# A change to a kernel

A Trainium2 kernel in raw Bass. Each change is traced through the code before it is run; then its result is given, and at the end why.

## The inputs

From the reference program:

~~~python
D_MODEL = 2048
BATCH = 1
SEQ = 256
DEPTH = 1
ATT_HEADS = 16
ATT_KV_HEADS = 2
ATT_HEAD_DIM = 64
ATT_WIDTH = ATT_HEADS * ATT_HEAD_DIM
ATT_KV_WIDTH = ATT_KV_HEADS * ATT_HEAD_DIM
WINDOW = 128
ATT_BLOCK = 128
ROPE_DIM = ATT_HEAD_DIM // 4
ROPE_THETA = 500000.0
M_HEADS = 4
M_QK_DIM = 128
M_V_DIM = 256
M_QK_WIDTH = M_HEADS * M_QK_DIM
M_WIDTH = M_HEADS * M_V_DIM
M_CHUNK = 64
CONV_WIDTH = 4
D_FF = 5632
NORM_EPS = 1e-6
NEG_INF = -1e30
N_MOD = 9
PROJ_SIZES = (ATT_WIDTH, ATT_KV_WIDTH, ATT_KV_WIDTH,
              2 * M_QK_WIDTH, M_WIDTH,
              M_HEADS, M_HEADS, M_WIDTH,
              2 * D_MODEL)
PROJ_OUT = sum(PROJ_SIZES)
kernel_name = "hybrid_swa_mlstm_macaron_adaln"
_drawn_inputs = setup_inputs
def setup_inputs(seed: int = 0) -> dict:
    key = jax.random.key(seed)
    ks = jax.random.split(key, 24)
    f32 = jnp.float32
    D = D_MODEL
    def nrm(k, shape, scale):
        return jax.random.normal(k, shape, f32) * scale
    x = nrm(ks[0], (BATCH, SEQ, D), 1.0)
    c = nrm(ks[1], (BATCH, D), 1.0)
    offset = jax.random.randint(ks[2], (BATCH, 1), 0, 4096, dtype=jnp.int32)
    positions = (offset + jnp.arange(SEQ, dtype=jnp.int32)[None, :]).astype(jnp.int32)
    return {
        'x': x,
        'c': c,
        'positions': positions,
        'w_ada': nrm(ks[3], (DEPTH, D, N_MOD * D), 0.5 * D ** -0.5),
        'b_ada': nrm(ks[4], (DEPTH, N_MOD * D), 0.02),
        'norm1_g': 1.0 + nrm(ks[5], (DEPTH, D), 0.02),
        'ffn1_w_in': nrm(ks[6], (DEPTH, D, 2 * D_FF), D ** -0.5),
        'ffn1_w_out': nrm(ks[7], (DEPTH, D_FF, D), D_FF ** -0.5),
        'norm2_g': 1.0 + nrm(ks[8], (DEPTH, D), 0.02),
        'w_in': nrm(ks[9], (DEPTH, D, PROJ_OUT), D ** -0.5),
        'conv_w': nrm(ks[10], (DEPTH, CONV_WIDTH, 2 * M_QK_WIDTH), CONV_WIDTH ** -0.5),
        'conv_b': nrm(ks[11], (DEPTH, 2 * M_QK_WIDTH), 0.02),
        'b_igate': nrm(ks[12], (DEPTH, M_HEADS), 0.1),
        'b_fgate': jnp.linspace(3.0, 6.0, M_HEADS, dtype=f32)[None, :] + nrm(ks[13], (DEPTH, M_HEADS), 0.1),
        'sinks': nrm(ks[14], (DEPTH, ATT_HEADS), 1.0),
        'mlstm_norm_g': 1.0 + nrm(ks[15], (DEPTH, M_WIDTH), 0.02),
        'w_att_up': nrm(ks[16], (DEPTH, ATT_WIDTH, D), ATT_WIDTH ** -0.5),
        'w_mlstm_up': nrm(ks[17], (DEPTH, M_WIDTH, D), M_WIDTH ** -0.5),
        'w_out': nrm(ks[18], (DEPTH, D, D), D ** -0.5),
        'norm3_g': 1.0 + nrm(ks[19], (DEPTH, D), 0.02),
        'ffn2_w_in': nrm(ks[20], (DEPTH, D, 2 * D_FF), D ** -0.5),
        'ffn2_w_out': nrm(ks[21], (DEPTH, D_FF, D), D_FF ** -0.5),
        'final_g': 1.0 + nrm(ks[22], (D,), 0.02),
    }
def setup_inputs(seed=0):
    import zlib
    import numpy as np
    out = dict(_drawn_inputs(seed))
    spreads = {}
    factors = {'b_ada': 3.692,
     'norm1_g': 8.0,
     'norm2_g': 8.0,
     'conv_b': 200.0,
     'b_igate': 200.0,
     'sinks': 64.0,
     'mlstm_norm_g': 173.365,
     'norm3_g': 24.266,
     'final_g': 22.374,
     'conv_w': 4.383}
    for name, (base, spread) in spreads.items():
        noise = np.random.default_rng([zlib.crc32(name.encode()), seed]).standard_normal(out[name].shape)
        drawn = base * np.exp(spread * noise) if base else spread * noise
        out[name] = __import__('jax').numpy.asarray(drawn.astype(out[name].dtype))
    for name, factor in factors.items():
        out[name] = (out[name] * factor).astype(out[name].dtype)
    return out
~~~

## The kernel

This version passes the check below. Parts that the changes do not touch are left out, as marked.

~~~python
from contextlib import ExitStack
import numpy as np
import concourse.bass as bass
from concourse import mybir
F32 = mybir.dt.float32
F32R = mybir.dt.float32r
I32 = mybir.dt.int32
ALU = mybir.AluOpType
ACT = mybir.ActivationFunctionType
AX = mybir.AxisListType
P = 128
NC = 512
# ... lines 13 to 19 left out
TWO_PI_A = 6.28125
# ... lines 21 to 26 left out
def build(nc, x, c, positions, w_ada, b_ada, norm1_g, ffn1_w_in, ffn1_w_out, norm2_g, w_in,
          conv_w, conv_b, b_igate, b_fgate, sinks, mlstm_norm_g, w_att_up, w_mlstm_up, w_out,
          norm3_g, ffn2_w_in, ffn2_w_out, final_g, out):
    T, D = x.shape[1], x.shape[2]
    TT = T // P
    KD = D // P
    FF = ffn1_w_out.shape[1]
    HQ = sinks.shape[1]
    ATT = w_att_up.shape[1]
    HD = ATT // HQ
    MH = b_igate.shape[1]
    MW = w_mlstm_up.shape[1]
    MV = MW // MH
    MQK2 = conv_w.shape[2]
    DK = MQK2 // (2 * MH)
# ... lines 42 to 46 left out
    OM = OV + KVW
    OMV = OM + MQK2
# ... lines 49 to 51 left out
    OG = OO + MW
# ... lines 53 to 82 left out
    for name, (kind, first) in ADA.items():
# ... lines 84 to 89 left out
        return next(k for k, (first, n) in enumerate(flush_at) if first <= half_row < first + n)
    def ada_tile(name, i, j):
        kind, first = ADA[name]
# ... lines 93 to 99 left out
    GROUPS_AT = {3: (0, 1, 2), 4: (3,), 5: (4,), 6: (5,), 7: (6, 7)}
    FIRST_AT = {0: (0, 1), 1: (2,), 2: (3,), 8: (4, 5), 9: (6,), 10: (7,)}
# ... lines 102 to 107 left out
    SH1, SC1, GT1, SH2, SC2, GT2, SH3, SC3, GT3 = range(9)
    with ExitStack() as ctx:
# ... lines 110 to 113 left out
        def sem(name):
            return ctx.enter_context(nc.semaphore(name))
# ... lines 116 to 120 left out
        act_hi = sb("act_hi", [P, KD, T], F32R)
        act_lo = sb("act_lo", [P, KD, T], F32R)
# ... lines 123 to 138 left out
        (buf_a, buf_b), (k_t, xpad, rope_t), (par_in, bada_in) = shared(
            [("buf_a", [P, TT, NC], F32), ("buf_b", [P, TT, NC], F32)],
            [("k_t", [HD, KV, T], F32), ("xpad", [P, 2, CONV - 1 + T], F32),
             ("rope_t", [P, 4, (HQ + KV) * HALF], F32)],
            [("par_in", [P, P], F32), ("bada_in", [P, 2, P], F32)])
        ident = sb("ident", [P, P])
        ones = sb("ones", [P, P])
        tri = sb("tri", [P, P])
        mask = sb("mask", [P, 2 * P])
        dg = sb("dg", [P, TT, P])
# ... lines 149 to 151 left out
        mod = sb("mod", [P, 9 * KD])
# ... lines 153 to 155 left out
        gain = sb("gain", [P, KD])
        st = sb("st", [P, 8, 2])
# ... lines 158 to 168 left out
        proj = sb("proj", [P, TT, OG])
# ... lines 170 to 174 left out
        pr = psum("pr", [P, NC])
        params_in = sem("params_in")
        rows_in = sem("rows_in")
        x_in = sem("x_in")
# ... lines 179 to 197 left out
        gt_diag = sem("gt_diag")
        gt_mm = sem("gt_mm")
        gt_ok = sem("gt_ok")
        h_ok = sem("h_ok")
        ss_ok = sem("ss_ok")
# ... lines 203 to 208 stand in the diff
        xt_lo = sem("xt_lo")
        dve_step = sem("dve_step")
        act_step = sem("act_step")
        proj_ok = sem("proj_ok")
        rope_ang = sem("rope_ang")
# ... lines 214 to 226 left out
        o_ok = sem("o_ok")
# ... lines 228 to 248 left out
        m_num = sem("m_num")
# ... lines 250 to 258 left out
        for name, src, n in (("g1", norm1_g.rearrange("a (k p) -> (a k) p", p=P), KD),
                             ("g2", norm2_g.rearrange("a (k p) -> (a k) p", p=P), KD),
                             ("g3", norm3_g.rearrange("a (k p) -> (a k) p", p=P), KD),
                             ("conv_w", conv_w.rearrange("a j (k p) -> (a j k) p", p=P), CONV * MQK2 // P),
                             ("conv_b", conv_b.rearrange("a (k p) -> (a k) p", p=P), MQK2 // P),
                             ("c", c.rearrange("a (k p) -> (a k) p", p=P), KD),
# ... lines 265 to 289 left out
        def _(sp):
            for src, n, row in par_rows:
                sp.dma_start(par_in[row:row + n, :], src).then_inc(params_in, 16)
            sp.dma_start(bada_in[:, 0, :], bada_rows[0:P, :]).then_inc(params_in, 16)
            sp.dma_start(bada_in[0:NB - P, 1, :], bada_rows[P:NB, :]).then_inc(params_in, 16)
            def load_ada(name, i, j):
                what = ada_tile(name, i, j)
                if what is None:
                    return
                tile, half_row, kt = what
                if not (isinstance(tile, int) and tile < ADA_RING):
                    sp.wait_ge(ada_done, tile - (ADA_RING - 1))
                sp.dma_start(ada_w[:, j % ADA_RING, :],
                             wada[:, bass.ds(kt, 1), ROW[half_row] * ADA_W:(ROW[half_row] + 1) * ADA_W])\
                    .then_inc(ada_in[j % ADA_RING], 16)
            def load(ph, i, j, src, kn, w=NC):
                cidx = ph.c0 + ph.per * i + j
                if not (isinstance(cidx, int) and cidx < RING):
                    sp.wait_ge(unit_used, 2 * (cidx - (RING - 1)))
                sp.dma_start(raw[:, j % RING, 0:kn, 0:w], src).then_inc(raw_in[j % RING], 16)
            def ffn_chunk(name, i, g, pos, j):
                src = w_ffn_in[int(name[3])][:, (j % 4) * 4:(j % 4) * 4 + 4, bass.ds(g * NC + (j // 4) * FF, NC)]
# ... lines 312 to 314 left out
            sp.dma_start(sink_row[:, :], sinks.broadcast_to([P, HQ])).then_inc(rows_in, 16)
            sp.dma_start(gb_row[:, 0, :], b_igate.broadcast_to([P, MH])).then_inc(rows_in, 16)
            sp.dma_start(gb_row[:, 1, :], b_fgate.broadcast_to([P, MH])).then_inc(rows_in, 16)
            sp.dma_start(h[:, :, :], x_tok).then_inc(x_in, 16)
# ... lines 319 to 322 left out
            def load_ffn(f):
                g0 = 0
                for p, ng in enumerate(PARTS):
                    name = f"ffn{f}_in{p}"
                    def ffn_in(i, first, name=name, g0=g0):
                        for j in range(8):
# ... lines 329 to 335 left out
                            if name in ADA:
                                load_ada(name, i, j)
                    over(sp, ng, ffn_in)
                    name = f"ffn{f}_out{p}"
                    def ffn_out(b, first, name=name, g0=g0, ng=ng):
                        for j in range(4):
                            src = w_ffn_out[f][:, g0 * 4 + j * ng:g0 * 4 + (j + 1) * ng, bass.ds(b * NC, NC)]
                            load(plan[name], b, j, src, ng)
                            if name in ADA:
                                load_ada(name, b, j)
                    over(sp, 4, ffn_out)
                    g0 += ng
            load_ffn(1)
            def proj_pair(name, col0):
                def body(i, first):
                    for j in range(8):
                        src = w_in_k[:, (j % 4) * 4:(j % 4) * 4 + 4,
                                     bass.ds(i * (2 * NC) + (col0 + (j // 4) * NC), NC)]
                        load(plan[name], i, j, src, 4)
                        if name in ADA:
                            load_ada(name, i, j)
                over(sp, 4, body)
            proj_pair("proj", 0)
            for j in range(4):
                load(plan["rest"], 0, j, w_in_k[:, j * 4:j * 4 + 4, 8 * NC:OG], 4, REST_W)
            proj_pair("gates", OG)
            def up(i, first):
                for j in range(4):
                    w = w_att_k if j < 2 else w_m_k
# ... lines 365 to 375 stand in the diff
                    load(plan["wout"], i, j, w_out_k[:, j * 4:j * 4 + 4, bass.ds(i * NC, NC)], 4)
                    load_ada("wout", i, j)
            over(sp, 4, wout)
            sp.wait_ge(nat_ok, plan["up"].nat0 + 4)
            sp.dma_start(fin_row[:, :], final_g.rearrange("(a d) -> a d", a=1).broadcast_to([P, D]))\
                .then_inc(fin_in, 16)
            load_ffn(2)
            for q in range(4):
                sp.wait_ge(fin_ok, q + 1)
                cols = slice((q % 2) * (D // 2), (q % 2 + 1) * (D // 2))
                sp.dma_start(out_tok[:, q // 2, cols], h[:, q // 2, cols]).then_inc(stored, 16)
            sp.wait_ge(stored, 64)
        @block.gpsimd
        def _(pool):
            pool.memset(ident[:, :], 0.0)
            pool.memset(ones[:, :], 1.0)
# ... lines 392 to 394 left out
            pool.affine_select(out=ident[:, :], in_=ident[:, :], compare_op=ALU.not_equal, fill=1.0,
# ... lines 396 to 411 left out
        def _(pe):
            def unit(ph, i, j, half, k0, n, a_hi, a_lo, bank, start, stop, w=NC):
                u = 2 * (ph.c0 + ph.per * i + j) + half
                pe.wait_ge(lo_done, u + 1)
                for kk in range(n):
                    w_hi = hi[:, (2 * j + half) % 4, kk, 0:w]
                    w_lo = lo[:, j % RING, 2 * half + kk, 0:w]
                    for tt in range(TT):
# ... lines 420 to 423 left out
                        mm = pe.matmul(ps, a_lo[:, k0 + kk, tok], w_hi, start=False,
                                       stop=stop and kk == n - 1)
                mm.then_inc(unit_used, 1)
            def transposes(nb):
                pe.wait_ge(nat_ok, nb + 1)
                for b in (0, 1):
                    for ft in (0, 1):
                        for tt in range(TT):
                            mm = pe.transpose(px[:, b, ft * T + tt * P:ft * T + (tt + 1) * P],
                                              buf_b[:, tt, (2 * b + ft) * P:(2 * b + ft + 1) * P], ident[:, :])
                    mm.then_inc(nat_tr, 1)
            def flush(half_row):
# ... lines 436 to 440 left out
                if first > 2 * GT1 + 1:
                    pe.wait_ge(gt_ok, 8 if first > 14 else 4)
                for s in range(8 * halves):
                    mm = pe.matmul(pm[:, s:s + 1], ada_acc[:, (first + s // 8) % 2, (s % 8) * P:(s % 8 + 1) * P],
                                   ones[:, 0:1], start=True, stop=True)
                mm.then_inc(flushed, 1)
            def gate_rows(n):
                pe.wait_ge(gt_diag, n + 1)
                for q in range(4):
                    if q >= 2:
                        pe.wait_ge(gt_ok, 4 * n + q - 1)
                    pe.matmul((pr, pm)[q % 2][:, :], ones[:, :], gt_row[:, q * NC:(q + 1) * NC],
                              start=True, stop=True).then_inc(gt_mm, 1)
            def in_body(ph, i, first, nat, turn_group=None, g0=0, step=None):
# ... lines 455 to 459 left out
                for n_, (j, half, k0, n) in enumerate(units(8, 4)):
                    if n_ == 8:
# ... lines 462 to 465 left out
                        elif first and ph.b0 > 0:
# ... lines 467 to 469 left out
                    if turn_group and n_ < 8:
                        pe.wait_ge(xt_lo, g0 + n_ + 1)
                    unit(ph, i, j, half, k0 % KD, n, act_hi, act_lo, pa if n_ < 8 else pb, n_ % 8 == 0, n_ % 8 == 7)
                    if turn_group and n_ < 6:
                        turn_group(n_ + 2)
            def out_phase(ph, kn, nat_last, gate=None):
                for b in range(4):
# ... lines 477 to 479 left out
                    pe.wait_ge(free, use0 + b // 2)
                    for j, half, k0, n in units(4, kn):
                        if b == 0 and k0 < 4 * (kn - 1) < k0 + n + 1 or (b == 0 and k0 == 4 * (kn - 1)):
                            pe.wait_ge(nat_lo, 2 * (nat_last + 1))
                        unit(ph, b, j, half, k0, n, hid_hi, hid_lo, bank, (j, half) == (0, 0),
# ... lines 485 to 505 stand in the diff
                for n_ in range(16):
                    j, half = FIRST_CHUNKS[n_ // 2], n_ % 2
                    g = 2 * (j % 4) + half
                    if n_ == 8:
                        flush(2)
# ... lines 511 to 513 left out
                    pe.wait_ge(xt_lo, g + 1)
                    unit(ph, 0, n_ // 2, half, 2 * g, 2, act_hi, act_lo, pa if j < 4 else pb, g == 0, g == 7)
                    if n_ in (0, 1, 8, 9):
                        norm_group(0, (2, 3, 6, 7)[n_ % 8 + 2 * (n_ // 8)])
            def ffn(f):
                for p, ng in enumerate(PARTS):
# ... lines 520 to 528 left out
                    def body(i, first):
# ... lines 530 to 532 left out
                        in_body(ph, i, first, True, turn_group=(lambda g: norm_group(n, g)) if first and p == 0 else None,
                                g0=(0, 8, 24)[n])
# ... lines 535 to 552 left out
            def proj_step(n_):
                if n_ == 6:
                    pe.wait_ge(rope_ok, 1)
                    for g in range(KV):
                        for tt in range(TT):
                            mm = pe.transpose(pr[0:HD, g * T + tt * P:g * T + (tt + 1) * P],
                                              proj[:, tt, OK + g * HD:OK + (g + 1) * HD], ident[:, :])
                    mm.then_inc(kt_mm, 1)
                if n_ in (5, 7, 9, 11):
# ... lines 562 to 566 left out
                    for qk in (0, 1):
                        for tt in range(TT):
                            cs = OM + qk * (MQK2 // 2) + hd * DK
                            mm = pe.transpose(px[:, hd % 2, qk * T + tt * P:qk * T + (tt + 1) * P],
                                              proj[:, tt, cs:cs + DK], ident[:, :])
                    mm.then_inc(m_tr, 1)
# ... lines 573 to 578 left out
            for n_, (j, half, k0, n) in enumerate(units(4, 4)):
# ... lines 580 to 586 left out
                if n_ == 7:
                    pe.wait_ge(g_diag, 1)
                    pe.wait_ge(kt_ok, 1)
                    for tt in range(TT):
                        mm = pe.matmul((pr, pm)[tt][:, :], ones[:, :], dgm[:, tt, :, :].rearrange("p a b -> p (a b)"),
                                       start=True, stop=True)
                    mm.then_inc(g_row, 1)
            def q_turn(n):
                pe.wait_ge(q_in, n + 1)
                for tt in range(TT):
                    mm = pe.transpose(px[:, 0, tt * P:(tt + 1) * P], q_st[:, tt, :], ident[:, :])
                mm.then_inc(q_mm, 1)
            def scores(n):
                pe.wait_ge(q_ok, n + 1)
                if not (isinstance(n, int) and n == 0):
                    pe.wait_ge(o_ok, n)
                for hh in (0, 1):
                    pe.matmul(pm[:, hh * P:(hh + 1) * P], q_t[:, hh, 0:P], k_g[:, 0:P], start=True, stop=True)
                    mm = pe.matmul(pr[:, hh * T:(hh + 1) * T], q_t[:, hh, P:T], k_g[:, :], start=True, stop=True)
                mm.then_inc(sc_mm, 1)
            def p_turn(n):
                pe.wait_ge(p_ok, n + 1)
                for hh in (0, 1):
                    for b in range(3):
                        mm = pe.transpose(px[:, hh, b * P:(b + 1) * P], s_sb[:, hh, b * P:(b + 1) * P], ident[:, :])
                mm.then_inc(pt_mm, 1)
            def values(n, g):
                pe.wait_ge(pt_ok, n + 1)
                for hh in (0, 1):
                    v0, v1 = (proj[:, tt, bass.ds(g * HD + OV, HD)] for tt in range(TT))
                    pe.matmul(pm[:, hh * HD:(hh + 1) * HD], p_t[:, hh, 0, :], v0, start=True, stop=True)
                    dst = pm[:, (2 + hh) * HD:(3 + hh) * HD]
                    pe.matmul(dst, p_t[:, hh, 1, :], v0, start=True, stop=False)
                    mm = pe.matmul(dst, p_t[:, hh, 2, :], v1, start=False, stop=True)
                mm.then_inc(o_mm, 1)
            def heads_step(i, n_):
                g = i // 2
                if n_ == 0:
                    pe.wait_ge(m_pad, MH)
# ... lines 626 to 634 left out
                if n_ == 4:
                    pe.wait_ge(m_a, i + 1)
                    pe.wait_ge(mx_ok, 2 * i + 1)
                    for b in range(3):
                        mm = pe.transpose(pr[:, b * P:(b + 1) * P], w_sb[:, b * P:(b + 1) * P], ident[:, :])
                    mm.then_inc(m_at, 1)
# ... lines 641 to 645 left out
                if n_ == 8:
                    pe.wait_ge(m_atok, i + 1)
                    v0, v1 = (proj[:, tt, bass.ds(i * MV + OMV, MV)] for tt in range(TT))
                    pe.matmul(pr[:, 0:MV], a_t[:, 0, :], v0, start=True, stop=True)
                    pe.matmul(pr[:, MV:2 * MV], a_t[:, 1, :], v0, start=True, stop=False)
                    pe.matmul(pr[:, MV:2 * MV], a_t[:, 2, :], v1, start=False, stop=True).then_inc(m_num, 1)
# ... lines 652 to 657 left out
                    values(2 * i + 1, g)
            over(pe, 4, lambda i, first: in_body(plan["gates"], i, first, False, step=lambda n_: heads_step(i, n_)))
            ph = plan["up"]
            def out_group(g):
                if g == 4:
                    pe.wait_ge(m_out, MH)
# ... lines 664 to 670 stand in the diff
                    out_group(1)
                for n_, (j, half, k0, n) in enumerate(units(4, 4)):
                    if n_ == 0:
                        pe.wait_ge(pa_free, ph.a0 + i)
                    if n_ == 4:
                        if not first:
                            transposes(ph.nat0 + i - 1)
                        pe.wait_ge(pb_free, ph.b0 + i)
                    if first:
                        pe.wait_ge(xt_lo, 16 + n_ + 1)
                    unit(ph, i, j, half, k0, n, act_hi, act_lo, pa if n_ < 4 else pb, n_ % 4 == 0, n_ % 4 == 3)
                    if first and n_ < 6:
                        out_group(n_ + 2)
            over(pe, 4, up)
# ... lines 685 to 688 left out
        def _(act):
            steps = [0]
            def link(ins):
                steps[0] += 1
                ins.then_inc(act_step, 1)
                act.wait_ge(act_step, steps[0])
# ... lines 695 to 722 left out
            def squares(h_blocks, b):
                act.wait_ge(h_ok, h_blocks)
                for tt in range(TT):
                    ins = act.activation(buf_b[:, tt, :], h[:, tt, b * NC:(b + 1) * NC], ACT.Square,
                                         accum_out=ss4[:, tt, b:b + 1])
                ins.then_inc(ss_ok, 1)
            def out_phase(ph, kn, nat_last, gate=None, scale=1.0, sq=None):
                for b in range(4):
                    for n_, (j, half, k0, n) in enumerate(units(4, kn)):
# ... lines 732 to 734 left out
                        if b == 1 and n_ == 3 and gate is not None:
                            for q in range(4):
                                act.wait_ge(gt_mm, 4 * gate + q + 1)
                                act.activation(gt_row[:, q * NC:(q + 1) * NC], (pr, pm)[q % 2][:, :],
                                               ACT.Copy, scale=scale).then_inc(gt_ok, 1)
                        if b > 0 and n_ == 5 and sq is not None:
                            squares(sq + b, b - 1)
            def turn_affine(g, count, scale, bias):
                act.wait_ge(xt_mm, count + 1)
                if count >= 2:
                    act.wait_ge(xt_lo, count - 1)
                if scale is None:
                    act.copy(buf_a[:, g % 2, :], px[:, g % 2, :]).then_inc(xt_f, 1)
                    return
                for k in (0, 1):
                    kt = 2 * g + k
# ... lines 751 to 769 stand in the diff
                    act.wait_ge(unit_used, 2 * (k.c0 + k.per * i) + (12 if first else 8))
                    if not (isinstance(i, int) and k.nat0 + i == 0):
                        act.wait_ge(nat_ok, k.nat0 + i)
                    act.activation(buf_a[:, :, :], pa[:, :, :], ACT.Silu).then_inc(pa_free, 1)
                return run
            def ffn(f, mid):
                for p, ng in enumerate(PARTS):
# ... lines 777 to 780 left out
                    out_phase(plan[name], ng, ph.nat0 + ng - 1,
                              gate={"ffn1_out0": 0, "ffn2_out0": 2}.get(name), scale=0.5,
                              sq=(8 if f == 1 else 24) if p == 2 else None)
            act.wait_ge(par_ok, 1)
            act.activation(cond[:, :], par[:, PAR["c"]:PAR["c"] + KD], ACT.Silu).then_inc(cond_ok, 1)
            act.wait_ge(rope_ang, 1)
            act.activation(ang[:, 6:8, :, :], ang[:, 4:6, :, :], ACT.Sin).then_inc(trig_ok, 1)
            act.wait_ge(x_in, 16)
            act.wait_ge(bada_ok, 1)
            for b in range(3):
                for tt in range(TT):
                    ins = act.activation(buf_b[:, tt, :], h[:, tt, b * NC:(b + 1) * NC], ACT.Square,
                                         accum_out=ss4[:, tt, b:b + 1])
                link(ins)
            for tt in range(TT):
                ins = act.activation(buf_b[:, tt, :], h[:, tt, 3 * NC:], ACT.Square, accum_out=ss4[:, tt, 3:4])
            ins.then_inc(ss_ok, 4)
# ... lines 798 to 809 left out
            def proj_step(n_):
                if n_ == 9:
                    act.wait_ge(kt_mm, 1)
                    act.copy(k_t[:, :, :], pr[0:HD, :].rearrange("p (g t) -> p g t", g=KV)).then_inc(kt_ok, 1)
# ... lines 814 to 824 left out
            for n_, (j, half, k0, n) in enumerate(units(4, 4)):
# ... lines 826 to 832 left out
                if n_ == 5:
                    act.wait_ge(m_conv, MH)
                    for hd in range(MH):
                        for qk in (0, 1):
                            cb = PAR["conv_b"] + qk * MH + hd
                            dst = m_cols(hd, qk)
                            ins = act.activation(dst, dst, ACT.Silu, bias=par[:, cb:cb + 1])
                    ins.then_inc(m_qk, 1)
            act.wait_ge(g_row, 1)
            act.copy(r_row[:, :, 0:P], pr[:, :].rearrange("p (a t) -> p a t", a=MH))
            act.copy(r_row[:, :, P:T], pm[:, :].rearrange("p (a t) -> p a t", a=MH)).then_inc(g_rowok, 1)
            gp = plan["gates"]
            def rest_evac(n_):
# ... lines 846 to 848 left out
                act.copy(proj[:, :, 8 * NC:OG], pa[:, :, 0:REST_W]).then_inc(pa_free, 1)
            def pair_in(n):
# ... lines 851 to 853 left out
                act.copy(q_st[:, :, :], proj[:, :, bass.ds(n * (2 * HD), 2 * HD)]).then_inc(q_in, 1)
            def pair_q(n, g):
# ... lines 856 to 858 left out
                act.copy(q_t[:, 1, :], px[HD:2 * HD, 0, 0:T]).then_inc(q_ok, 1)
            def pair_exp(n):
                act.wait_ge(mx_ok, n + 1)
                act.activation(m_st[:, 6, :], m_st[:, 5, :], ACT.Exp)
                for hh in (0, 1):
                    for b, cols in ((0, slice(0, P)), (1, slice(P, 3 * P))):
                        o = 2 * b + hh
                        ins = act.activation(s_sb[:, hh, cols], s_sb[:, hh, cols], ACT.Exp,
                                             bias=m_st[:, 4, o:o + 1], accum_out=m_st[:, 7, o:o + 1])
                ins.then_inc(p_ok, 1)
# ... lines 869 to 872 left out
            def heads_step(i, n_):
                if n_ == 0:
                    pair_in(2 * i)
                    act.wait_ge(m_qk, 1)
                    for qk in (0, 1):
                        src = proj[:, :, bass.ds(i * DK + (OM + qk * (MQK2 // 2)), DK)]
                        ins = act.copy(mq_t[:, qk, :].rearrange("p (t c) -> p t c", t=TT), src)
                    ins.then_inc(m_q, 1)
# ... lines 881 to 891 left out
                if n_ == 7:
                    act.wait_ge(m_at, i + 1)
                    act.copy(a_t[:, :, :], pr[:, 0:3 * P].rearrange("p (b t) -> p b t", b=3)).then_inc(m_atok, 1)
# ... lines 895 to 898 left out
                if n_ == 12:
                    act.wait_ge(m_h, i + 1)
                    for tt in range(TT):
                        ins = act.activation((w_sb, s_sb[:, 0, :])[tt][:, 0:MV], proj[:, tt, bass.ds(i * MV + OMV, MV)],
                                             ACT.Square, accum_out=h_sq[:, 0, tt, bass.ds(i, 1)])
                    ins.then_inc(m_ss, 1)
# ... lines 905 to 912 left out
            ph = plan["up"]
            def m_group(g):
                turn_affine(g, 16 + g, lambda k: par[:, PAR["mg"] + k - 8:PAR["mg"] + k - 7], lambda k: 0.0)
            def up(i, first):
                for n_, (j, half, k0, n) in enumerate(units(4, 4)):
                    split(ph, i, j, half, n)
                    if first and n_ == 2:
                        act.wait_ge(m_var, 1)
                        act.activation(h_sq[:, 2, :, :], h_sq[:, 1, :, :], ACT.Sqrt).then_inc(m_rt, 1)
                    if first:
                        for g in OUT_AT.get(n_, ()):
                            if g < 4:
                                turn_affine(g, 16 + g, None, None)
                            else:
                                m_group(g)
                    if first and n_ == 3:
                        act.activation(proj[:, :, OO:OG], proj[:, :, OO:OG], ACT.Sigmoid).then_inc(proj_ok, 1)
# ... lines 930 to 933 left out
                            act.wait_ge(pb_free, gp.b0 + 4)
                        for c0 in (0, D):
                            g_ = gates[:, :, bass.ds(i * NC + c0, NC)]
                            act.activation(g_, g_, ACT.Sigmoid).then_inc(gate_sig, 1)
                if not first:
                    nat_evac_at(ph.nat0 + i - 1, i - 1)
# ... lines 940 to 945 stand in the diff
        def _(dve):
            steps = [0]
            def link(ins):
                steps[0] += 1
                ins.then_inc(dve_step, 1)
                dve.wait_ge(dve_step, steps[0])
            def split(ph, i, j, half, n, w=NC):
# ... lines 953 to 955 left out
                dve.tensor_tensor(lo[:, j % RING, s, 0:w], raw[:, j % RING, s, 0:w],
                                  hi[:, (2 * j + half) % 4, 0:n, 0:w].bitcast(F32), ALU.subtract)\
                    .then_inc(lo_done, 1)
            def ada(name, i, j):
                what = ada_tile(name, i, j)
                kind = ADA[name][0]
                if what is None:
                    if j == 0:
                        dve.wait_ge(flushed, flush_no(ADA[name][1] - 2) + 1)
                        dve.memset(ada_acc[:, ADA[name][1] % 2, :], 0.0).then_inc(ada_zero, 1)
                    return
                tile, half_row, kt = what
                dve.wait_ge(ada_in[j % ADA_RING], 16 * ada_use(name, i, j))
                wt = ada_w[:, j % ADA_RING, :]
                acc = ada_acc[:, half_row % 2, :]
                if isinstance(kt, int) and kt == 0:
                    if half_row > 1:
                        dve.wait_ge(flushed, flush_no(half_row - 2) + 1)
                    dve.tensor_scalar(acc, wt, cond[:, 0:1], None, ALU.mult).then_inc(ada_done, 1)
                    return
                dve.wait_ge(ada_done, tile - 1 if kind == "pair" else tile)
                if kind == "late":
                    dve.wait_ge(ada_zero, 1)
                dve.scalar_tensor_tensor(out=acc, in0=wt, scalar=cond[:, bass.ds(kt, 1)], in1=acc,
                                         op0=ALU.mult, op1=ALU.add).then_inc(ada_done, 1)
            def ada_use(name, i, j):
# ... lines 982 to 987 stand in the diff
                dve.wait_ge(flushed, e + 1)
                for k in range(halves):
                    row = ROW[first + k]
                    cols = slice(8 * row, 8 * (row + 1))
                    ins = dve.tensor_tensor(mod[:, cols], pm[:, 8 * k:8 * (k + 1)], bada[:, cols], ALU.add)
                ins.then_inc(mod_ok, 1)
            def nat_evac(nb, slot):
                for b in (0, 1):
                    dve.wait_ge(nat_hi, 2 * nb + b + 1)
                    k = 4 * slot + 2 * b
                    dve.tensor_tensor(hid_lo[:, bass.ds(k, 2), :], px[:, b, :].rearrange("p (k t) -> p k t", k=2),
                                      hid_hi[:, bass.ds(k, 2), :].bitcast(F32), ALU.subtract).then_inc(nat_lo, 1)
            def hidden(ph, i):
                dve.wait_ge(unit_used, 2 * (ph.c0 + ph.per * (i + 1)))
                dve.wait_ge(pa_free, ph.a0 + i + 1)
                dve.tensor_tensor(buf_b[:, :, :], buf_a[:, :, :], pb[:, :, :], ALU.mult)\
# ... lines 1004 to 1022 left out
            def add_out(ph, b, gate):
                bank, free = (pa, pa_free) if b % 2 == 0 else (pb, pb_free)
                dve.wait_ge(unit_used, 2 * (ph.c0 + ph.per * (b + 1)))
                if b == 0:
                    dve.wait_ge(gt_ok, 4 * gate + 4)
                row = gt_row[:, b * NC:(b + 1) * NC].unsqueeze(1).broadcast_to([P, TT, NC])
                dve.tensor_tensor(buf_a[:, :, :], bank[:, :, :], row, ALU.mult).then_inc(free, 1)
# ... lines 1030 to 1032 left out
                dve.tensor_tensor(hs, hs, buf_a[:, :, :], ALU.add).then_inc(h_ok, 1)
            def out_phase(name, kn, nat_last, hid_tail, gate, flush_m=(), diag_m=None):
                ph = plan[name]
                for b in range(4):
                    for n_, (j, half, k0, n) in enumerate(units(4, kn)):
# ... lines 1038 to 1043 left out
                        if n_ == 7 and b == 0:
# ... lines 1045 to 1047 left out
                            if diag_m is not None:
# ... lines 1049 to 1051 left out
                                dve.tensor_tensor(gt_row[:, :].rearrange("p (k q) -> p k q", k=KD), idb, col,
                                                  ALU.mult).then_inc(gt_diag, 1)
# ... lines 1054 to 1056 left out
            def rstd(n):
                dve.wait_ge(ss_ok, 4 * n + 4)
                link(dve.tensor_reduce(st[:, 0, :], ss4[:, :, :], AX.X, ALU.add))
                dve.tensor_scalar(st[:, 1, :], st[:, 0, :], 1.0 / D, EPS, ALU.mult, ALU.add).then_inc(rt_ok, 1)
                dve.wait_ge(rt_ok, 2 * n + 2)
                link(dve.reciprocal(st[:, 3, :], st[:, 2, :]))
                newton(st[:, 3, :], st[:, 1, :], st[:, 4, :], st[:, 5, :], st[:, 6, :])
            def newton(r, v, t0, t1, res):
                link(dve.tensor_tensor(t0, r, r, ALU.mult))
                link(dve.tensor_tensor(t1, t0, v, ALU.mult))
                link(dve.tensor_scalar(t1, t1, -0.5, 1.5, ALU.mult, ALU.add))
                link(dve.tensor_tensor(res, r, t1, ALU.mult))
            def turn_split(groups, count0):
                for g in groups:
                    dve.wait_ge(xt_f, count0 + g + 1)
                    src = buf_a[:, g % 2, :].rearrange("p (k t) -> p k t", k=2)
                    ks = slice(2 * g, 2 * g + 2)
                    dve.tensor_copy(act_hi[:, ks, :], src).then_inc(xt_hi, 1)
                    dve.wait_ge(xt_hi, count0 + g + 1)
                    dve.tensor_tensor(act_lo[:, ks, :], src, act_hi[:, ks, :].bitcast(F32), ALU.subtract)\
                        .then_inc(xt_lo, 1)
            def diagonals(n):
                rstd(n)
                for tt in range(TT):
                    dve.tensor_scalar(dg[:, tt, :], ident[:, :], st[:, 6, tt:tt + 1], None, ALU.mult)
            def gains(sc, g, k0, k1, ready):
                if (sc, k0) == (SC1, 0):
                    dve.wait_ge(mod_ok, 1)
                elif sc == SC1:
                    dve.wait_ge(mod_ok, 2)
# ... lines 1087 to 1098 stand in the diff
                    ph = plan[name]
                    ffn_in(name, ng, mid)
                    oname = f"ffn{f}_out{p}"
                    tail = out_phase(oname, ng, ph.nat0 + ng - 1, lambda: hidden(ph, ng - 1),
                                    0 if f == 1 else 2,
                                    flush_m={"ffn1_out0": (4,), "ffn1_out1": (7,), "ffn1_out2": (10,),
                                             "ffn2_out0": (16,)}.get(oname, ()),
                                    diag_m={"ffn1_out0": GT1, "ffn2_out0": GT3}.get(oname))
                    nxt = {"ffn1_out0": 6, "ffn1_out1": 9}.get(oname)
# ... lines 1108 to 1116 left out
            def angles():
                dve.wait_ge(rows_in, 64)
                link(dve.tensor_copy(st[:, 7, :], pos_i[:, :]))
                base = ang[:, 0, :, :]
                link(dve.tensor_tensor(base, st[:, 7, :].unsqueeze(2).broadcast_to([P, TT, HALF]),
                                       inv_f[:, :].unsqueeze(1).broadcast_to([P, TT, HALF]), ALU.mult))
                dve.tensor_scalar(ang[:, 2, :, :], base, 1.0 / (2 * np.pi), None, ALU.mult)
                link(dve.tensor_scalar(ang[:, 3, :, :], base, 1.0 / (2 * np.pi), 0.25, ALU.mult, ALU.add))
                link(dve.tensor_scalar(ang[:, 2:4, :, :], ang[:, 2:4, :, :], ROUND_MAGIC, None, ALU.add))
                link(dve.tensor_scalar(ang[:, 2:4, :, :], ang[:, 2:4, :, :], ROUND_MAGIC, None, ALU.subtract))
                for part in (TWO_PI_A, TWO_PI_B, TWO_PI_C):
                    src = (base, base) if part == TWO_PI_A else (ang[:, 4, :, :], ang[:, 5, :, :])
                    dve.scalar_tensor_tensor(out=ang[:, 4, :, :], in0=ang[:, 2, :, :], scalar=-part, in1=src[0],
                                             op0=ALU.mult, op1=ALU.add)
                    link(dve.scalar_tensor_tensor(out=ang[:, 5, :, :], in0=ang[:, 3, :, :], scalar=-part, in1=src[1],
                                                  op0=ALU.mult, op1=ALU.add))
                link(dve.tensor_scalar(ang[:, 5, :, :], ang[:, 5, :, :], float(np.pi / 2), None, ALU.add))
# ... lines 1134 to 1141 left out
            dve.wait_ge(bada_ok, 1)
            dve.wait_ge(cond_ok, 1)
            angles()
            diagonals(0)
            over(dve, 4, lambda i, first: [ada("start0", i, j) for j in range(8)])
            def first_norm(n_):
# ... lines 1148 to 1166 stand in the diff
                dve.wait_ge(pa_free, ph.a0 + 3)
                dve.wait_ge(pb_free, ph.b0 + 2)
                HR = HQ + KV
                for tt in range(TT):
                    qk = proj[:, tt, 0:OV].rearrange("p (h d) -> p h d", d=HD)
                    x1, x2 = qk[:, :, 0:HALF], qk[:, :, HALF:ROT]
                    sin = ang[:, 6, tt, :].unsqueeze(1).broadcast_to([P, HR, HALF])
                    cos = ang[:, 7, tt, :].unsqueeze(1).broadcast_to([P, HR, HALF])
                    r = [rope_t[:, k, :].rearrange("p (h d) -> p h d", d=HALF) for k in range(4)]
                    dve.tensor_tensor(r[0], x1, cos, ALU.mult)
                    dve.tensor_tensor(r[1], x2, sin, ALU.mult)
                    dve.tensor_tensor(r[2], x2, cos, ALU.mult)
                    link(dve.tensor_tensor(r[3], x1, sin, ALU.mult))
                    dve.tensor_tensor(x1, r[0], r[1], ALU.subtract)
                    link(dve.tensor_tensor(x2, r[2], r[3], ALU.add))
                dve.memset(xpad[:, :, 0:CONV - 1], 0.0).then_inc(rope_ok, 1)
            def conv(hd):
                dve.wait_ge(m_pad, hd + 1)
                dve.wait_ge(rope_ok, 1)
                for s in range(CONV):
                    for qk in (0, 1):
                        cw = PAR["conv_w"] + s * (MQK2 // P) + qk * MH + hd
                        src = xpad[:, qk, s:s + T].rearrange("p (t c) -> p t c", t=TT)
                        dst = m_cols(hd, qk)
                        if s == 0:
                            ins = dve.tensor_scalar(dst, src, par[:, cw:cw + 1], None, ALU.mult)
                        else:
                            ins = dve.scalar_tensor_tensor(out=dst, in0=src, scalar=par[:, cw:cw + 1],
                                                           in1=dst, op0=ALU.mult, op1=ALU.add)
                    if s < CONV - 1:
                        link(ins)
                ins.then_inc(m_conv, 1)
# ... lines 1199 to 1215 left out
            for n_, (j, half, k0, n) in enumerate(units(4, 4)):
# ... lines 1217 to 1230 left out
                if n_ == 6:
# ... lines 1232 to 1237 left out
                    for tt in range(TT):
                        ins = dve.tensor_tensor(dgm[:, tt, :, :], ident[:, :].unsqueeze(1).broadcast_to([P, MH, P]),
# ... lines 1240 to 1242 left out
            count = [0]
            def chain(i, ins):
                count[0] += 1
                ins.then_inc(dve_step, 1)
                dve.wait_ge(dve_step, heads_base + i * HEAD_LINKS + count[0])
            def soft_a(i, n):
# ... lines 1249 to 1262 left out
                dve.tensor_scalar(m_st[:, 4, :], m_st[:, 3, :], -1.0, None, ALU.mult).then_inc(mx_ok, 1)
# ... lines 1264 to 1267 left out
            def att_out(n):
                dve.wait_ge(o_mm, n + 1)
                for b in range(TT):
                    dst = proj[:, b, bass.ds(n * (2 * HD), 2 * HD)].rearrange("p (a d) -> p a d", a=2)
                    src = pm[:, 2 * b * HD:2 * (b + 1) * HD].rearrange("p (a d) -> p a d", a=2)
                    ins = dve.tensor_tensor(dst, src, m_st[:, 8, 2 * b:2 * b + 2].unsqueeze(2).broadcast_to([P, 2, HD]),
                                            ALU.mult)
                ins.then_inc(o_ok, 1)
            def heads_step(i, n_):
# ... lines 1277 to 1311 left out
                if n_ == 11:
                    dve.wait_ge(m_num, i + 1)
                    for tt in range(TT):
                        ins = dve.tensor_scalar(proj[:, tt, bass.ds(i * MV + OMV, MV)], pr[:, tt * MV:(tt + 1) * MV],
                                                m_st[:, 11, 2 + tt:3 + tt], None, ALU.mult)
                    ins.then_inc(m_h, 1)
# ... lines 1318 to 1333 left out
            def head_norms():
                dve.wait_ge(m_ss, MH)
# ... lines 1336 to 1343 left out
            def head_gates():
                dve.wait_ge(proj_ok, 1)
                for hd in range(MH):
                    for tt in range(TT):
                        vs = slice(OMV + hd * MV, OMV + (hd + 1) * MV)
                        os = slice(OO + hd * MV, OO + (hd + 1) * MV)
                        ins = dve.scalar_tensor_tensor(out=proj[:, tt, vs], in0=proj[:, tt, vs],
                                                       scalar=h_sq[:, 3, tt, hd:hd + 1], in1=proj[:, tt, os],
                                                       op0=ALU.mult, op1=ALU.mult)
                    ins.then_inc(m_out, 1)
            ph = plan["up"]
            def mix_a(i):
                dve.wait_ge(unit_used, 2 * (ph.c0 + ph.per * i) + 4)
                dve.wait_ge(gate_sig, 2 * i + 1)
                dve.wait_ge(xt_lo, 24)
                dve.tensor_tensor(buf_a[:, :, :], pa[:, :, :], gates[:, :, bass.ds(i * NC, NC)], ALU.mult)\
                    .then_inc(pa_free, 1)
            def mix_b(i):
                dve.wait_ge(unit_used, 2 * (ph.c0 + ph.per * i) + 8)
                dve.wait_ge(gate_sig, 2 * i + 2)
                dve.tensor_tensor(buf_b[:, :, :], pb[:, :, :], gates[:, :, bass.ds(i * NC + D, NC)], ALU.mult)\
# ... lines 1365 to 1367 left out
                dve.tensor_tensor(buf_b[:, :, :], buf_b[:, :, :], buf_a[:, :, :], ALU.add).then_inc(nat_ok, 1)
            def up(i, first):
                for n_, (j, half, k0, n) in enumerate(units(4, 4)):
# ... lines 1371 to 1373 left out
                            mix_b(i - 1)
                    if first and n_ == 2:
                        head_norms()
                    if first:
                        turn_split(OUT_AT.get(n_, ()), 16)
                    if first and n_ == 3:
# ... lines 1380 to 1389 stand in the diff
            tail2 = out_phase("wout", 4, ph.nat0 + 3, lambda: mix_b(3), 1, flush_m=(14,), diag_m=GT2)
            def mid3(n_):
# ... lines 1392 to 1398 stand in the diff
            for q in range(4):
                cols = slice((q % 2) * (D // 2), (q % 2 + 1) * (D // 2))
                dve.scalar_tensor_tensor(out=h[:, q // 2, cols], in0=h[:, q // 2, cols],
                                         scalar=st[:, 6, q // 2:q // 2 + 1], in1=fin_row[:, cols],
                                         op0=ALU.mult, op1=ALU.mult).then_inc(fin_ok, 1)
_INS = ['x', 'c', 'positions', 'w_ada', 'b_ada', 'norm1_g', 'ffn1_w_in', 'ffn1_w_out', 'norm2_g', 'w_in',
# ... lines 1405 to 1422 left out
~~~

## The check

Each version is built for the chip and then run in the instruction-level simulator with its race detector on. The run must end, and the outputs must be finite and agree with the reference within bounds. A version can fail by a data race, a semaphore race, a deadlock, NaN or inf, wrong values, a read of memory that it has not written, or a refusal by the build. The simulator fills memory that was never written with NaN and refuses most reads of bytes that still belong to an earlier tile.

## Change 1, to the kernel above

~~~diff
--- before.py
+++ after.py
@@ -203,6 +203,7 @@
         rt_ok = sem("rt_ok")
         diag_ok = sem("diag_ok")
         gain_ok = sem("gain_ok")
+        rms_row = sem("rms_row")
         xt_mm = sem("xt_mm")
         xt_f = sem("xt_f")
         xt_hi = sem("xt_hi")
@@ -365,11 +366,11 @@
                     load(plan["up"], i, j, w[:, (j % 2) * 4:(j % 2) * 4 + 4, bass.ds(i * NC, NC)], 4)
                     if not first:
                         load_ada("up", i, j)
-                if first:
-                    sp.wait_ge(o_ok, HQ // 2)
-                    sp.wait_ge(m_num, MH)
-                    for j in range(4):
-                        load_ada("up", i, j)
+                    elif j == 1:
+                        sp.wait_ge(o_ok, HQ // 2)
+                        sp.wait_ge(m_num, MH)
+                        for tile in range(4):
+                            load_ada("up", i, tile)
             over(sp, 4, up)
             def wout(i, first):
                 for j in range(4):
@@ -485,21 +486,29 @@
                              k0 + n == 4 * kn)
                         if b == 0 and (j, half) == (1, 1):
                             transposes(nat_last)
-            def turn(g, count, src, diag):
+            def turn(g, count, src):
                 if count >= 2:
                     pe.wait_ge(xt_f, count - 1)
                 for k in (0, 1):
                     for tt in range(TT):
                         dst = px[:, g % 2, k * T + tt * P:k * T + (tt + 1) * P]
-                        if diag:
-                            mm = pe.matmul(dst, src(tt, 2 * g + k), dg[:, tt, :], start=True, stop=True)
-                        else:
-                            mm = pe.transpose(dst, src(tt, 2 * g + k), ident[:, :])
+                        mm = pe.transpose(dst, src(tt, 2 * g + k), ident[:, :])
                 mm.then_inc(xt_mm, 1)
             def norm_group(n, g):
                 if g == 0:
+                    if n == 0:
+                        pe.wait_ge(x_in, 16)
+                    else:
+                        pe.wait_ge(h_ok, (0, 9, 13)[n])
+                if g == 2:
+                    pe.wait_ge(h_ok, (0, 12, 16)[n])
+                turn(g, (0, 8, 24)[n] + g, lambda tt, k: h[:, tt, k * P:(k + 1) * P])
+                if g == 1:
                     pe.wait_ge(diag_ok, n + 1)
-                turn(g, (0, 8, 24)[n] + g, lambda tt, k: h[:, tt, k * P:(k + 1) * P], True)
+                    if n > 0:
+                        pe.wait_ge(gt_ok, 4 * n)
+                    pe.matmul(pr[:, 0:T], ones[:, :], dg[:, :, :].rearrange("p a b -> p (a b)"),
+                              start=True, stop=True).then_inc(rms_row, 1)
             def first_body(ph):
                 norm_group(0, 0)
                 norm_group(0, 1)
@@ -664,7 +673,7 @@
                 if g == 0:
                     pe.wait_ge(o_ok, HQ // 2)
                 turn(g, 16 + g, lambda tt, k: proj[:, tt, k * P:(k + 1) * P] if k < 8
-                     else proj[:, tt, OMV + (k - 8) * P:OMV + (k - 7) * P], False)
+                     else proj[:, tt, OMV + (k - 8) * P:OMV + (k - 7) * P])
             def up(i, first):
                 if first:
                     out_group(0)
@@ -751,19 +760,22 @@
                     ins = act.activation(buf_a[:, g % 2, k * T:(k + 1) * T], px[:, g % 2, k * T:(k + 1) * T],
                                          ACT.Identity, scale=scale(kt), bias=bias(kt))
                 ins.then_inc(xt_f, 1)
+            def root_table():
+                act.activation(st[:, 2, :], ones[:, 0:TT], ACT.Sqrt)
             def root(n):
                 act.wait_ge(rt_ok, 2 * n + 1)
                 act.activation(st[:, 2, :], st[:, 1, :], ACT.Sqrt).then_inc(rt_ok, 1)
             def norm(n, h_blocks, sh, g0, n_):
                 if n_ == (3 if n > 0 else 0):
                     if n > 0:
+                        root_table()
                         squares(h_blocks, 3)
                         root(n)
                     act.wait_ge(diag_ok, n + 1)
                 for g in (FIRST_AT if n == 0 else GROUPS_AT).get(n_, ()):
                     if (n, g) == (0, 4):
                         act.wait_ge(gain_ok, 1)
-                    turn_affine(g, g0 + g, lambda k: gain[:, k:k + 1], lambda k: mod[:, sh * KD + k:sh * KD + k + 1])
+                    turn_affine(g, g0 + g, lambda k: gain[:, k:k + 1], lambda k: 0.0)
             def silu(k):
                 def run(i):
                     first = isinstance(i, int) and k.nat0 + i == 0
@@ -940,6 +952,7 @@
             over(act, 4, up)
             out_phase(plan["wout"], 4, ph.nat0 + 3, gate=1, sq=12)
             ffn(2, lambda n_: norm(2, 16, SH3, 24, n_))
+            root_table()
             squares(28, 3)
             root(3)
         @block.vector
@@ -982,6 +995,22 @@
                 tiles = 4 if ADA[name][0] == "one" else 8
                 it = i - 1 if ADA[name][0] == "late" else i
                 return ada_first[name] // ADA_RING + (tiles // ADA_RING) * it + j // ADA_RING + 1
+            def norm_split(groups, n, sh, count0):
+                for g in groups:
+                    dve.wait_ge(xt_f, count0 + g + 1)
+                    dve.wait_ge(rms_row, n + 1)
+                    t = buf_a[:, g % 2, :].rearrange("p (k t) -> p k t", k=2)
+                    link(dve.tensor_tensor(t, t, pr[:, 0:T].unsqueeze(1).broadcast_to([P, 2, T]), ALU.mult))
+                    shift = [mod[:, sh * KD + 2 * g + k:sh * KD + 2 * g + k + 1] for k in (0, 1)]
+                    for k in (0, 1):
+                        ins = dve.tensor_scalar(act_hi[:, 2 * g + k, :], t[:, k, :], shift[k], None, ALU.add)
+                    ins.then_inc(xt_hi, 1)
+                    dve.wait_ge(xt_hi, count0 + g + 1)
+                    for k in (0, 1):
+                        ins = dve.scalar_tensor_tensor(out=act_lo[:, 2 * g + k, :], in0=t[:, k, :], scalar=shift[k],
+                                                       in1=act_hi[:, 2 * g + k, :].bitcast(F32),
+                                                       op0=ALU.add, op1=ALU.subtract)
+                    ins.then_inc(xt_lo, 1)
             def mod_row(half_row):
                 e = flush_no(half_row)
                 first, halves = flush_at[e]
@@ -1087,12 +1116,12 @@
                 dve.scalar_tensor_tensor(out=gain[:, k0:k1], in0=mod[:, sc * KD + k0:sc * KD + k1], scalar=1.0,
                                          in1=par[:, PAR[g] + k0:PAR[g] + k1], op0=ALU.add, op1=ALU.mult)\
                     .then_inc(ready, 1)
-            def norm(n, sc, g, g0, n_):
+            def norm(n, sh, sc, g, g0, n_):
                 if n_ == 3:
                     diagonals(n)
                     dve.wait_ge(mod_ok, flush_no(2 * sc + 1) + 1)
                     gains(sc, g, 0, KD, diag_ok)
-                turn_split(GROUPS_AT.get(n_, ()), g0)
+                norm_split(GROUPS_AT.get(n_, ()), n, sh, g0)
             def ffn(f, mid):
                 for p, ng in enumerate(PARTS):
                     name = f"ffn{f}_in{p}"
@@ -1148,19 +1177,19 @@
                 if n_ == 0:
                     mod_row(0)
                     gains(SC1, "g1", 0, KD // 2, diag_ok)
-                turn_split(FIRST_AT.get(n_, ()) if n_ < 8 else (), 0)
+                norm_split(FIRST_AT.get(n_, ()) if n_ < 8 else (), 0, SH1, 0)
                 for tile in START1_TILES.get(n_, ()):
                     ada("start1", tile // 8, tile % 8)
                 if n_ == 7:
                     mod_row(2)
                     gains(SC1, "g1", KD // 2, KD, gain_ok)
-                turn_split(FIRST_AT.get(n_, ()) if n_ >= 8 else (), 0)
+                norm_split(FIRST_AT.get(n_, ()) if n_ >= 8 else (), 0, SH1, 0)
             tail = ffn(1, first_norm)
             def mid2(n_):
                 if n_ == 3:
                     tail()
                     mod_row(11)
-                norm(1, SC2, "g2", 8, n_)
+                norm(1, SH2, SC2, "g2", 8, n_)
             ph = plan["proj"]
             def rope():
                 dve.wait_ge(trig_ok, 1)
@@ -1380,10 +1409,9 @@
                         head_gates()
                     if half == 1 and not first:
                         ada("up", i, j)
+                    if first and n_ >= 4:
+                        ada("up", i, n_ - 4)
                 mix_a(i)
-                if first:
-                    for j in range(4):
-                        ada("up", i, j)
                 if not first:
                     nat_evac(ph.nat0 + i - 1, i - 1)
             over(dve, 4, up)
@@ -1392,7 +1420,7 @@
                 if n_ == 3:
                     tail2()
                     mod_row(15)
-                norm(2, SC3, "g3", 24, n_)
+                norm(2, SH3, SC3, "g3", 24, n_)
             ffn(2, mid3)()
             rstd(3)
             dve.wait_ge(fin_in, 16)
~~~

### Trace

1. Hunks in diff order.
   - New semaphore `rms_row`.
   - SP `up`: the first trip's four `load_ada("up", i, tile)` and the waits on `o_ok` and `m_num` move from after j=3 to after j=1.
   - PE `turn`: always a transpose with `ident`. `norm_group` waits `x_in` or `h_ok`, and after g=1 waits `diag_ok`, then does a matmul of `ones` and `dg` into `pr[:, 0:T]`, incrementing `rms_row`.
   - `out_group`: drops the flag.
   - ACT: `root_table` writes `st[:, 2, :]`, and the `norm` bias becomes 0.0.
   - DVE: `norm_split` multiplies `buf_a` by `pr`, adds the shift from `mod`, and writes `act_hi` and `act_lo`. `norm` and `first_norm` call it.
   - DVE `up`: first-trip `ada` calls move to n_=4..7, ahead of `mix_a(i)`.

2. Arithmetic. Old: the matmul with `dg` gave h[t,k]·r[t], then gain and shift. New: px = h transposed, and ACT gives gain·h. `pr[p,t]` = sum over q of 1·dg[q,t] = r[t], since `dg` is diagonal in each tt. DVE multiplies by it and adds the shift. `act_lo` = (t + shift) − act_hi, by `op0=ALU.add, op1=ALU.subtract`. The value is the same. Output is 256 fp32 columns, within one bank.

3. Is h complete when PE reads it? Each `add_out` increments `h_ok` once: 4 per out phase, 12 after ffn1, 16 after wout. For n=1, `h_ok` 9 means part 2's b=0, columns 0..511. Groups 0 and 1 read k=0..3, which is exactly 0..511. Group 2 waits 12. For n=2, 13 and 16 match. ACT's own `squares(sq + b, b - 1)` with sq=8 uses the same numbering. For n=0, `x_in` 16 is the full single DMA.

4. Is px free now that `diag_ok` no longer precedes group 0? The last user of px before n=1 is `transposes(nat_last)`. PE itself waits `nat_lo, 2 * (nat_last + 1)` in b=0 of that out phase, so DVE has finished reading px, and DVE waits `nat_hi` before that. The turn's own waits, `xt_f` 7 and 8 for counts 8 and 9, are met by norm 0. For n=2, wout has the same `nat_lo` wait.

5. At n=0 the start-up users of px and `pr`, and the readiness of `ident` on PE, lie partly in lines left out. DVE waits `bada_ok` and `cond_ok` before the start0 tiles. `mod_row(0)` waits `flushed`, and the old `norm_group(0, 0)` already blocked on the `diag_ok` behind it, so that flush stands earlier in PE order. A flush needs those tiles accumulated, so its `ada_done` dependency would put the start-up evacuations first; the wait itself is not printed.

6. `pr` ownership. n=1: the earlier writer printed is `gate_rows(0)`, read by ACT, whose fourth `gt_ok` is waited by `gt_ok, 4 * n` = 4. n=2: 8, after gate 1. Next writers: `gate_rows(0)` waits `gt_diag` from DVE, later than the n=0 splits; the k transposes wait `rope_ok`, later than n=1; `gate_rows(2)` waits `gt_diag` 3, later than n=2. DVE reads `pr` only after `rms_row, n + 1`. The PSUM page's bank × quadrant collision is therefore excluded for these accesses. Only one tensor input is in PSUM, as that page requires of VectorE.

7. Could PE's wait on `diag_ok` at g=1 lock? DVE produces it from `diagonals(n)`, which needs `ss_ok` and `rt_ok` from ACT. Both engines reach the norm at n_=3 after splitting units 0..3 of the new phase, and none of this needs a new xt group. PE then issues the rms matmul, `xt_lo` of g=0 follows, and unit 0 runs. Group 2's turn waits `xt_f` 9, given by ACT's group 0. ACT's group 2 waits `xt_lo` 9, given by DVE's first split. No cycle.

8. `norm_split` hazards. The multiply is linked before t is read, which answers the Trainium skill's warning on the Vector engine page that DRAIN does not protect a same-engine read-after-write. `act_hi` is read after `xt_hi, count0 + g + 1`; the increment is on the k=1 instruction, and k=0 precedes it in a FIFO engine. `buf_a[:, g % 2]` is rewritten by ACT only after `xt_lo, count - 1`. The shift in `mod`: `gains` waits `mod_ok` 1, then 2 for groups 4..7 at n=0, and `norm` waits `flush_no(2 * sc + 1) + 1`, later than the SH rows. The extra links raise `steps[0]`; `heads_base` is set in a line left out, so whether it follows the count is not shown.

9. `root_table`. Is `st[:, 2, :]` still being read by the previous reciprocal? ACT passed `diag_ok` n, which DVE raises after that linked reciprocal. Against `root(n)`: `squares` increments `ss_ok` after the table instruction, DVE answers with `rt_ok` 2n+1, and `root` waits on it. For n=3 the chain is the same. `ones` was initialised long before. `bias` 0.0 with Identity is already the form in `m_group`.

10. SP and DVE in `up`, first trip. SP loads raw 0 and 1, waits `o_ok` 8 and `m_num` 4 (all inside the gates phase), then loads ada 0..3, then raw 2 and 3. DVE uses ada 0 at n_=4, raw chunk 2. Does an ada load wait on DVE? `load_ada` waits `ada_done, tile - (ADA_RING - 1)`. With ring 4 and base B, tile B+3 waits B, all earlier tiles, and nothing in `up` blocks. With ring 2, tile B+2 would wait B+1, which DVE gives only at n_=4, possibly after raw chunk 2: a cycle. `ADA_RING` is in lines left out, so this cannot be decided. `ada_use` divides 4 and 8 by the ring, which allows both.

11. Memory under `ada_w`. The waits on `o_ok` and `m_num` move with the loads, so whatever they protect is still protected. A protection that only came from raw j=3's `unit_used` wait would be lost. The shared layout is left out, and no printed line shows an overlap with `ada_w`. DVE's ada with kt=0 waits an earlier flush, and no `up` step on PE is needed for it.

12. Weighing. At n=1 and n=2 the new transposes, the `pr` row and `norm_split` all close on printed waits. The riskiest new access is DVE's read of `pr`, closed by `rms_row` and by `gt_ok, 4 * n` on the writer. The remaining doubt is the ada ring depth (a possible hang), then aliasing of `ada_w` (a possible race); neither is shown by a printed line. The forecast is a pass with that reserve.

Verdict before the run: it passes the check (chance of passing: 70 in 100).

### Result

The version passed the check.

## Why change 1 passed

A near version deadlocked:

~~~text
DeadlockException: Deadlock detected!
simulate(): machine quiescent with 5 timeline(s) still parked — deadlock:
  Core 0: PE waits for DVE, DVE waits for ACT, ACT waits for PE.
  The program has branches, so an instruction said to be still to come may never run.
  Core 0: PE is stuck at I-7605 (EventSemaphore, just before kernel.py:495): h_ok (Sem131) is 16 and must be >= 25. DVE I-16495 (TensorTensor, kernel.py:1062) would add 1, but comes 161 instructions after I-16121, where DVE is stuck; 11 more instructions would add to it.
[cut]
~~~

From that version to this one:

~~~diff
--- before.py
+++ after.py
@@ -500,7 +500,7 @@
                         pe.wait_ge(x_in, 16)
                     else:
-                        pe.wait_ge(h_ok, (0, 9, 25)[n])
+                        pe.wait_ge(h_ok, (0, 9, 13)[n])
                 if g == 2:
-                    pe.wait_ge(h_ok, (0, 12, 28)[n])
+                    pe.wait_ge(h_ok, (0, 12, 16)[n])
                 turn(g, (0, 8, 24)[n] + g, lambda tt, k: h[:, tt, k * P:(k + 1) * P])
                 if g == 1:
~~~

For n=1 and n=2 the change moves `norm_group`'s readiness from `diag_ok` to a direct count on `h_ok` (at n=0 to `x_in`), so PE can transpose the residual before its statistics exist. The count decides it. `add_out` adds one per column block, four per out phase. The three ffn1 out phases give 12 and `wout` adds 4, which makes 16. Groups 0 and 1 read columns 0..511, so 9 and 13 name the first block of the last phase before each norm. Group 2 waits 12 and 16, when all four blocks are in. `pe.wait_ge(h_ok, (0, 9, 13)[n])` therefore asks only for work already ahead in DVE's order.

The near version asked for 25 and 28 at n=2. Those values are reached only inside ffn2, whose three out phases add 12 and whose input is this norm. The message shows it: `h_ok` "is 16 and must be >= 25", with DVE I-16495 and "11 more instructions" still to add, 12 in all. PE waits for DVE, DVE for ACT, ACT for PE.

The other new risk, DVE reading `pr`, is held by `rms_row, n + 1`, and the overwrite of gate rows by `gt_ok, 4 * n`. The rule, that a wait may not need increments its own result feeds, comes from the code and the message.

On a chip. No chip run of this version is shown, and a pass in the simulator leaves that open.

The trace in hindsight. The forecast was right. Step 3 decided it: it counted 4 per out phase, 12 after ffn1 and 16 after `wout`, and matched 9, 12, 13 and 16 to the columns read. Steps 4, 6 and 9 recount correctly. Step 5 inferred an order from the old wait, as the start-up lines are left out. Step 7 placed the norm relative to the split of unit 3 without printed lines. Steps 8, 10 and 11 left `heads_base`, `ADA_RING` and the `ada_w` overlap open; the pass settles for this simulator run that none deadlocked, raced or gave wrong values. A second fault was named only as a doubt, and the passing version shows none.

To carry over. When a wait is moved to a cumulative semaphore shared by several phases, recount its total at that point and check that the increments asked for come before, not from, the work the wait releases.
